# A change to a kernel

A Trainium2 kernel in Tile. Each change is traced through the code before it is run; then its result is given, and at the end why.

## The inputs

From the reference program:

~~~python
D_MODEL = 1024
BATCH = 1
SEQ = 512
DEPTH = 2
CHUNK = 64
N_A_LAYERS = DEPTH // 2
N_B_LAYERS = DEPTH - N_A_LAYERS
HEAD_DIM = 64
N_MIX_HEADS = (3 * D_MODEL // 4) // HEAD_DIM
D_MIX = N_MIX_HEADS * HEAD_DIM
N_MEM_HEADS = 4
D_MEMQ = D_MODEL - D_MIX
N_MEM = 256
LORA_W = 64
LORA_A = 64
LORA_V = 32
LORA_G = 128
LN_X_EPS = 64e-5
RMS_EPS = 1e-6
LEFT_CHUNKS = 8
BAND = (LEFT_CHUNKS + 1) * CHUNK
PAD_LEN = LEFT_CHUNKS * CHUNK
REL_CLIP = 256
REL_TABLE = CHUNK + REL_CLIP
D_FF = 256 * ((8 * D_MODEL // 3 + 255) // 256)
CONV_W = 3
kernel_name = 'hybrid_rwkv7_chunkattn_yoco_mem'
~~~

The reference program's inputs, by name, type and shape:

~~~text
x: float32 [1, 512, 1024]
mem: float32 [1, 256, 1024]
mem_norm: float32 [1024]
ln1: float32 [2, 1024]
ln2: float32 [2, 1024]
w_out: float32 [2, 1024, 1024]
w_mem_kv: float32 [2, 1024, 512]
ffn_in: float32 [2, 1024, 5632]
ffn_conv: float32 [2, 3, 2816]
ffn_conv_b: float32 [2, 2816]
ffn_out: float32 [2, 2816, 1024]
a_w_in: float32 [1, 1024, 2560]
a_mu_rkv: float32 [1, 3, 768]
a_mu_x: float32 [1, 3, 1024]
a_w0: float32 [1, 768]
a_w1: float32 [1, 1024, 64]
a_w2: float32 [1, 64, 768]
a_a0: float32 [1, 768]
a_a1: float32 [1, 1024, 64]
a_a2: float32 [1, 64, 768]
a_g1: float32 [1, 1024, 128]
a_g2: float32 [1, 128, 768]
a_k_k: float32 [1, 768]
a_k_a: float32 [1, 768]
a_r_k: float32 [1, 12, 64]
a_lnx_w: float32 [1, 768]
a_lnx_b: float32 [1, 768]
a_mu_v: float32 [0, 1024]
a_v0: float32 [0, 768]
a_v1: float32 [0, 1024, 32]
a_v2: float32 [0, 32, 768]
ln_kv: float32 [1024]
w_kv: float32 [1024, 1536]
b_w_in: float32 [1, 1024, 1024]
b_rel: float32 [1, 12, 320]
ln_f: float32 [1024]
~~~

## The kernel

This version passes the check below. Parts that the changes do not touch are left out, as marked.

~~~python
import math
from contextlib import ExitStack
import numpy as np
import concourse.bass as bass
import concourse.tile as tile
from concourse import mybir
from concourse._compat import with_exitstack
F32 = mybir.dt.float32
F32R = mybir.dt.float32r
AF = mybir.ActivationFunctionType
ALU = mybir.AluOpType
AX = mybir.AxisListType
I32 = mybir.dt.int32
PSUM = bass.MemoryType.PSUM
P = 128
S = 512
KD = 8
NPAIR = 6
NFF = 22
NMEM = 256
NCH = 8
RMS_EPS = 1e-6
LN_X_EPS = 64e-5
_VEC = [
# ... lines 25 to 32 left out
VOFF = {}
# ... lines 34 to 37 left out
NVEC = _o
_CST = [("ident", 128), ("ones_d", 2), ("blk1", 128), ("blkc", 128), ("hs1", 2), ("hsm", 2),
        ("m1", 128), ("i64", 64), ("x0", 256)]
COFF = {}
# ... lines 42 to 45 left out
NCST = _o
def _constants():
    f = np.float32
    c = np.zeros((P, NCST), f)
    def put(name, a):
        o, n = COFF[name]
        c[:, o:o + n] = a
    i = np.arange(P)
    same = (i[:, None] // 64) == (i[None, :] // 64)
# ... lines 55 to 67 left out
    return c
def weave(gens, tc=None):
    live = [[g[0], float(g[1]), 0.0, 0.0, g[2] if len(g) > 2 else 0, None] for g in gens]
    now = 0.0
    while live:
        free = [e for e in live if e[5] is None or e[5]()]
        ready = [e for e in free if e[3] <= now]
        if not ready:
            now = min(e[3] for e in free)
            continue
        e = min(ready, key=lambda x: (x[1] <= 0, x[2] / (x[1] or 1.0)))
        e[5] = None
        try:
            with tc.high_priority(e[4]) if e[4] else ExitStack():
                y = next(e[0])
        except StopIteration:
            live.remove(e)
            continue
        if callable(y):
            e[5] = y
            continue
        cost, wait = y if isinstance(y, tuple) else (y, 0)
        now += cost
        e[2] += cost
        e[3] = now + wait
@with_exitstack
def trunk_kernel(ctx, tc, A, out):
    nc = tc.nc
    PE, V, SC, GP = nc.tensor, nc.vector, nc.scalar, nc.gpsimd
    cp = ctx.enter_context(tc.tile_pool(name="cp", bufs=1))
    wp = ctx.enter_context(tc.tile_pool(name="wp", bufs=3))
    dp = ctx.enter_context(tc.tile_pool(name="dp", bufs=1, space=bass.MemoryType.DRAM))
    banks = {}
    def open_banks(stack, **n):
        for k, b in n.items():
            banks[k] = stack.enter_context(tc.tile_pool(name="ps" + k, bufs=b, space=PSUM))
    open_banks(ctx, D=2)
    cst = cp.tile([P, NCST], F32, name="cst")
    vec = cp.tile([P, NVEC], F32, name="vec")
    r1h = cp.tile([P, KD, S], F32R, name="r1h")
    r1l = cp.tile([P, KD, S], F32R, name="r1l")
    acc = cp.tile([P, S], F32, name="acc")
    rho = cp.tile([P, S], F32, name="rho")
    rc = cp.tile([P, 4], F32, name="rc")
    def C(name, lo=0, n=None):
        o, w = COFF[name]
        return cst[:, o + lo:o + lo + (w if n is None else n)]
    def Vc(name, i):
        return vec[:, VOFF[name][0] + i:VOFF[name][0] + i + 1]
    def ps_d(shape=(P, S)):
        return banks["D"].tile(list(shape), F32, name="psd", tag="psd")
    def ps_s(shape=(P, S)):
        return banks["S"].tile(list(shape), F32, name="pss", tag="pss")
    def ps_l(shape=(P, S)):
        return banks["L"].tile(list(shape), F32, name="psl", tag="psl")
    def ps_f():
        return banks["F"].tile([P, S], F32, name="psf", tag="psf")
    def ups():
        return ps_s((P, 8, 64))
    def open_tmp(stack, n):
        banks["tmp"] = stack.enter_context(tc.tile_pool(name="ep", bufs=n))
    def tmp(dt=F32, shape=(P, S)):
        return banks["tmp"].tile(list(shape), dt, name="tmp", tag="tmp")
    lo_on = [0]
    def split_w(raw, n, src=None):
        hi = wp.tile([P, 1024], F32R, name="whi", tag="whi")
        lo = wp.tile([P, 1024], F32R, name="wlo", tag="wlo")
        SC.copy(hi[:, :n], raw)
        if src is not None:
            SC.activation(lo[:, :n], raw, AF.Copy, scale=-1.0)
            GP.dma_start(lo[:, :n], src, accum_op=ALU.add)
        else:
            V.tensor_tensor(lo[:, :n], raw, hi[:, :n], op=ALU.subtract)
        return hi, lo
    def load_w(src, n=1024):
        raw = wp.tile([P, 1024], F32, name="wraw", tag="wraw", bufs=2)
        nc.sync.dma_start(raw[:, :n], src)
        return split_w(raw[:, :n], n, src if lo_on[0] else None)
    def mm3(ps, wh, wl, ah, al, start, stop):
        PE.matmul(ps, wh, ah, start=start, stop=False)
        PE.matmul(ps, wh, al, start=False, stop=False)
        PE.matmul(ps, wl, ah, start=False, stop=stop)
    K8 = list(range(8))
    def dense(ps, units, act, order=None, start=True, stop=True):
        ks = [(w, j, k) for w, kk in units for j, k in enumerate(kk)]
        if order is not None:
# ... lines 154 to 164 left out
    def run(g):
        for y in g:
            assert not callable(y) or y()
    def pair_of(h_, l_):
        return lambda k: (h_[:, k], l_[:, k])
    def split_to(h_, l_, src):
        SC.copy(h_, src)
        V.tensor_tensor(l_, src, h_, op=ALU.subtract)
    def rsqrt_small(pool, a, n):
        r = pool.tile([P, 8], F32, name="rsq", tag="rsq")
        q = pool.tile([P, 8], F32, name="rsq2", tag="rsq2")
        V.tensor_scalar(r[:, :n].bitcast(I32), a.bitcast(I32), -0.5, 1597463007.0, op0=ALU.mult, op1=ALU.add)
        for _ in range(3):
            V.tensor_tensor(q[:, :n], r[:, :n], r[:, :n], op=ALU.mult)
            V.scalar_tensor_tensor(q[:, :n], q[:, :n], -0.5, a, op0=ALU.mult, op1=ALU.mult)
            V.scalar_tensor_tensor(r[:, :n], q[:, :n], 1.5, r[:, :n], op0=ALU.add, op1=ALU.mult)
        return r
    def norm_tile(src, m, gain, h_, l_):
        sq = acc if m == 0 else tmp()
        SC.activation(sq[:], src, AF.Square)
        if m:
            V.tensor_tensor(acc[:], acc[:], sq[:], op=ALU.add)
        if gain is not None:
            scaled_split(src, m, gain, h_, l_)
    def scaled_split(src, m, gain, h_, l_):
        SC.activation(h_[:, m], src, AF.Copy, scale=Vc(gain, m))
        V.scalar_tensor_tensor(l_[:, m], src, Vc(gain, m), h_[:, m], op0=ALU.mult, op1=ALU.subtract)
    def norm_rho(acc_, rho_, n=4, rc_=None):
        ps = ps_s()
        for t in range(n):
            PE.matmul(ps[:, 2 * t:2 * t + 2], acc_[:, t * P:(t + 1) * P], C("ones_d"), start=True, stop=True)
        a = cp.tile([P, 8], F32, name="rha", tag="rha")
# ... lines 197 to 206 left out
    def mem_attention(l, score, cost, dst, pr_tile, pt_tile):
        prs, pts = {}, {}
        def rows(f, hh):
            st = cp.tile([P, 16], F32, name="mst", tag="mst", bufs=2)
# ... lines 211 to 227 left out
        def turn(f, hh):
            for kt in range(2):
                ps = ps_s()
                for qt in range(4):
                    o = (qt % 2) * 256 + kt * P
                    PE.transpose(ps[:, qt * P:(qt + 1) * P], prs[f, hh, qt // 2][:, o:o + P], C("ident"))
                yield 430
                t_ = pts[f, hh, kt] = pt_tile(f, hh, kt)
                SC.copy(t_, ps[:])
        def values(f):
            pso = ps_s()
            for kt in range(2):
                for hh in range(2):
                    hs = slice(hh * 64, hh * 64 + 64)
                    PE.matmul(pso[hs, :], vm[l][:, kt, (f * 2 + hh) * 64:(f * 2 + hh + 1) * 64], pts[f, hh, kt],
                              start=kt == 0, stop=kt == 1)
            yield 1720
            dst(f, pso)
# ... lines 246 to 255 left out
    def mem_cost(score):
        return 2 * (2 * (2 * score + 2 * 430) + 1720)
    def out_ahead(l, act, order, n, pre):
        for m in range(n):
            w = load_w(A["w_out"][l, m])
            ps = ps_d()
            pre.append((w, ps))
            yield from dense(ps[:], [(w, K8)], act, order=order, stop=False)
# ... lines 264 to 277 left out
    def ffn(l, hp, act, h_, l_, xT, after, last=None):
        f3h = hp.tile([P, NFF - 8, S], F32R, name="f3h")
        f3l = hp.tile([P, NFF - 8, S], F32R, name="f3l")
        def hid(j):
            return (h_[:, j], l_[:, j]) if j < 8 else (f3h[:, j - 8], f3l[:, j - 8])
# ... lines 283 to 312 left out
    HS = (top, bot)
    mid = ctx.enter_context(tc.tile_pool(name="mid", bufs=1))
    xT = mid.tile([P, KD, S], F32, name="xT")
# ... lines 316 to 321 left out
    lp = actx.enter_context(tc.tile_pool(name="lp", bufs=1))
    kmT0 = lp.tile([P, 2, NMEM], F32, name="kmT0")
    vm0 = lp.tile([P, 2, 256], F32, name="vm0")
    vm = {0: vm0}
    kv1 = dp.tile([2, P, 2, 256], F32, name="kv1", tag="kv1")
    gsh = lp.tile([P, S], F32R, name="gsh")
    gsl = lp.tile([P, S], F32R, name="gsl")
    zw = lp.tile([P, S], F32R, name="zw")
    E = lp.tile([P, NCH, 65], F32, name="E")
    Tts = [lp.tile([P, NCH, 64], F32, name=f"Tt{n_}") for n_ in range(3)]
    om = lp.tile([P, 18], F32, name="om")
    blk1 = lp.tile([P, P], F32R, name="blk1")
    zs = lp.tile([P, S], F32R, name="zs")
    kneg = lp.tile([P, 6], F32, name="kneg")
    oka, kah = (lp.tile([P, 6], F32, name=n_) for n_ in ("oka", "kah"))
    aw0h = lp.tile([P, 12], F32, name="aw0h")
    kp = actx.enter_context(tc.tile_pool(name="kp", bufs=1))
    def kt_(name, shape=(P, S), bufs=None, dt=F32):
        if bufs is None:
            return kp.tile(list(shape), dt, name=name, tag=name)
        return kp.tile(list(shape), dt, name=name, tag=name, bufs=bufs)
    def flat(t, n):
        return t[:].rearrange("p a b c -> p (a b c)").rearrange("p (m s) -> p m s", m=n)
    def bc8(ap):
        return ap.unsqueeze(1).to_broadcast([P, 8, 64])
    def lora_load(idx):
        raw = wp.tile([P, 1024], F32, name="wraw", tag="wraw", bufs=2)
        nc.sync.dma_start(raw[:], A["lora"][idx])
        return raw
    nc.sync.dma_start(vec, A["vec"])
    xs = [kt_("Lr", (P, 32, 32))[:].rearrange("p a b -> p (a b)").rearrange("p (m s) -> p m s", m=2),
          kt_("MQ", (P, 8, 128))[:].rearrange("p a b -> p (a b)").rearrange("p (m s) -> p m s", m=2)]
    xs += [flat(kt_("AR", (P, NCH, 2, 64), bufs=2), 2) for _ in range(2)]
    lraw = []
    for q in range(4):
        nc.sync.dma_start(xs[q], A["xT"][:, 2 * q:2 * q + 2])
        if q == 0:
            lraw.append(lora_load(0))
    nc.sync.dma_start(cst, A["cst"])
    lraw.append(lora_load(1))
    memT = [flat(kt_("VT", (P, 3, NCH, 64), bufs=2), 6)[:, 0:4] for _ in range(2)]
    for u in range(2):
        nc.sync.dma_start(memT[u], A["memT"][:, 4 * u:4 * u + 4])
    GP.memset(acc[:, 0:1], 0.0)
    SC.activation(acc[:, 0:1], acc[:, 0:1], AF.Tanh)
# ... lines 367 to 370 left out
    hact = pair_of(r1h, r1l)
    mh, ml = (flat(kt_("ML", (P, 2, NCH, 192), bufs=2), 12)[:, 0:8].bitcast(F32R) for _ in range(2))
    macc = kt_("W", (P, 8, 64))[:].rearrange("p c t -> p (c t)")
    acc2 = kt_("Rq", (P, 8, 64), bufs=2)[:].rearrange("p c t -> p (c t)")
    mrc = lp.tile([P, 4], F32, name="mrc")
    def lora_split(idx, raw):
        w = split_w(raw[:], 1024)
        mraw = xT[:, 3 * idx:3 * idx + 2].rearrange("p m s -> p (m s)")
        r3 = raw[:].rearrange("p (k f) -> p k f", k=8)
        m3 = mraw.rearrange("p (k f) -> p k f", k=8)
        for nm, lo, hi_ in ([("mux_w", 0, 64), ("mux_a", 64, 128)] if idx == 0 else [("mux_g", 0, 128)]):
            o, n = VOFF[nm]
            V.tensor_tensor(m3[:, :, lo:hi_], r3[:, :, lo:hi_],
                            vec[:, o:o + 8].unsqueeze(2).to_broadcast([P, 8, hi_ - lo]), op=ALU.mult)
        return w, split_w(mraw, 1024)
    for m in range(KD):
# ... lines 387 to 389 left out
    for m in range(KD):
        x_, e, a_ = xs[m // 2][:, m % 2], (V, GP)[m // 4], (acc[:], acc2)[m // 4]
        sq = a_ if m % 4 == 0 else tmp()[:]
        SC.activation(sq, x_, AF.Square)
        if m % 4:
            e.tensor_tensor(a_, a_, sq, op=ALU.add)
    V.tensor_tensor(acc[:], acc[:], acc2, op=ALU.add)
    norm_rho(acc, rho[:])
# ... lines 398 to 418 left out
    def lora_pair(idx, w, wm):
        pa, pb = ps_l(), ps_l()
        yield from dense(pa[:], [(w, K8)], hact)
        yield from dense(pb[:], [(wm, K8)], hact)
        b_ = tmp()
        V.tensor_tensor(b_[:], pb[:], rho[:], op=ALU.mult)
        z = tmp()
        V.tensor_tensor(z[:], pa[:], rho[:], op=ALU.mult)
        V.tensor_tensor(z[:], z[:], b_[:], op=ALU.subtract)
        V.tensor_tensor(z[:, 1:S], z[:, 1:S], b_[:, 0:S - 1], op=ALU.add)
        if idx == 0:
            SC.activation(z[0:64, :], z[0:64, :], AF.Tanh)
            SC.copy(zw[0:64, :], z[0:64, :])
            SC.copy(zs[64:128, :], z[64:128, :])
            V.tensor_tensor(zw[64:128, :], z[0:64, :], zw[0:64, :], op=ALU.subtract)
            V.tensor_tensor(zs[0:64, :], z[64:128, :], zs[64:128, :], op=ALU.subtract)
# ... lines 435 to 438 left out
    def mem_kv():
        for l in range(2):
# ... lines 441 to 447 left out
            for u in range(2):
                wh, wl = load_w(A["w_memv"][l, u])
                for j in range(4):
                    k = u * 4 + j
                    for t in range(2):
                        ws = slice(j * 256, (j + 1) * 256)
                        ts = slice(t * P, (t + 1) * P)
                        pt = ps[t][:, :256]
                        PE.matmul(pt, mh[:, k, ts], wh[:, ws], start=k == 0, stop=False)
# ... lines 457 to 461 left out
            if l:
                nc.sync.dma_start(kv1[0], km)
                nc.sync.dma_start(kv1[1], vm_)
    MEMKV_COST = 2 * (16 * 648 + 8 * 650) + 600
    def c3(ap):
        return ap.rearrange("p (c t) -> p c t", c=NCH)
    I64 = COFF["i64"][0]
    def head_rsqrt(sq, sel, fix, bank):
        ps = bank()
        for t in range(4):
            PE.matmul(ps[:, 2 * t:2 * t + 2], sq[:, t * P:(t + 1) * P], C(sel), start=True, stop=True)
        a = kt_("hra", (P, 8), bufs=2)
        fix(a[:], ps[:, 0:8])
        r = rsqrt_small(kp, a[:], 8)
        yield 700, 3000
        bc = tmp()
        V.tensor_copy(bc[:].rearrange("p (g c) -> p g c", c=64), r[:].unsqueeze(2).to_broadcast([P, 8, 64]))
        pt = bank()
        for t in range(4):
            PE.transpose(pt[:, t * P:(t + 1) * P], bc[:, t * P:(t + 1) * P], C("ident"))
        yield pt
    U = [(c, h, HS[h], HS[1 - h]) for c in range(NCH) for h in range(2)]
    MC = 16 * 80
    def prepare(i, T):
        T["w"] = load_w(A["wA"][i * 3 + 1])
        wa = kt_("wa", (P, 2, P))
        for h in range(2):
            nc.sync.dma_start(wa[HS[h]], A["wa2"][i].rearrange("p (a f) -> p a f", a=2))
        wah = kt_("wah", (P, 2, P), dt=F32R)
        wal = kt_("wal", (P, 2, P), dt=F32R)
        split_to(wah[:], wal[:], wa[:])
        pz = ps_s()
        pa = ps_s()
        PE.matmul(pz[:], wah[:, 0], zw[:], start=True, stop=False)
        PE.matmul(pa[:], wah[:, 1], zs[:], start=True, stop=False)
        PE.matmul(pz[:], wal[:, 0], zw[:], start=False, stop=True)
        PE.matmul(pa[:], wal[:, 1], zs[:], start=False, stop=True)
        yield 860
        sig = tmp()
# ... lines 501 to 504 left out
        def proj(j, nm, nxt):
            w = T.pop("w")
            if nxt is not None:
                T["w"] = load_w(A["wA"][i * 3 + nxt])
            ps = ps_d()
            yield from dense(ps[:], [(w, K8)], hact)
            p_ = tmp()
            V.tensor_tensor(p_[:], ps[:], rho[:], op=ALU.mult)
            d = vs[i % 2] if nm == "v" else kt_("krv", bufs=2)[:]
            SC.activation(d, p_[:], AF.Copy, scale=om[:, j * 6 + i:j * 6 + i + 1])
            V.scalar_tensor_tensor(d[:, 1:S], p_[:, 0:S - 1], Vc("mu_" + nm, i), d[:, 1:S], op0=ALU.mult, op1=ALU.add)
            T[nm] = d
        dE = kt_("dE", (P, NCH), bufs=3)
        Ei = kt_("Ei")
        KB = KBs[i % 2]
        AR = kt_("AR", (P, NCH, 2, 64), bufs=2)
        Tt = Tts[i % 3]
        bon = kt_("bon", bufs=3)
        kn = kt_("kn")
        kh = kt_("kh")
        def decay():
            cum = tmp()
            V.tensor_tensor_scan(cum[:], acc[:], sig[:], 0.0, op0=ALU.mult, op1=ALU.add)
            SC.activation(E[:, :, 1:65], c3(cum[:]), AF.Exp, scale=-math.exp(-0.5))
            SC.copy(dE[:], E[:, :, 64])
            SC.activation(Ei[:], cum[:], AF.Exp, scale=math.exp(-0.5))
            yield 0
        def keys():
# ... lines 533 to 535 left out
            SC.activation(sq[:], kn[:], AF.Square)
            hr = head_rsqrt(sq, "hs1", lambda o, p: V.tensor_scalar(o, p, 1e-24, None, op0=ALU.max), ps_s)
            yield next(hr)
            pr_ = next(hr)
            V.tensor_tensor(kn[:], kn[:], pr_[:], op=ALU.mult)
            V.tensor_tensor(AR[:, :, 0, :], c3(kn[:]), E[:, :, 0:64], op=ALU.mult)
            b = tmp()
            V.scalar_tensor_tensor(b[:], th[:], 1.0, kn[:], op0=ALU.add, op1=ALU.mult)
            V.scalar_tensor_tensor(KB[:, :, 1, :], c3(b[:]), -0.5, c3(Ei[:]), op0=ALU.mult, op1=ALU.mult)
            f = tmp()
            SC.activation(f[:], th[:], AF.Identity, scale=kah[:, i:i + 1], bias=oka[:, i:i + 1])
            V.tensor_tensor(kh[:], k, f[:], op=ALU.mult)
            V.tensor_tensor(KB[:, :, 0, :], c3(kh[:]), c3(Ei[:]), op=ALU.mult)
            yield 430
            psl = ups()
            for c, h, ap, vp in U:
                PE.matmul(psl[ap, c], AR[ap, c, 0], KB[ap, c, 1], start=True, stop=True)
            Lc = kt_("Lc", (P, NCH, 32))
            d1 = dp.tile([4, NCH, 32, 32], F32, name="d1", tag="d1", bufs=2)
            for u in range(4):
                rw = slice(u * 32, u * 32 + 32)
                SC.copy(Lc[rw], psl[rw, :, u % 2 * 32:u % 2 * 32 + 32])
                nc.sync.dma_start(d1[u].rearrange("c i s -> i c s"), Lc[rw])
            SC.copy(KB[:, :, 2, :], KB[:, :, 0, :])
            Lr = kt_("Lr", (P, 32, 32))
            for g in range(4):
                nc.sync.dma_start(Lr[g * 32:g * 32 + 32], d1[:].rearrange("u c i s -> (u c) i s"))
            X = kt_("Xs", (P, 8, 32))
            V.tensor_copy(X[:].rearrange("p m i -> p (m i)"), C("x0"))
            for q in range(31):
                k, n = q // 4 + 1, 31 - q
                L1 = Lr[:, q + 1:, q:q + 1]
                if k <= 2:
                    for m in range(k):
                        V.scalar_tensor_tensor(X[:, m, q + 1:], L1[:, :, 0], X[:, m, q:q + 1], X[:, m, q + 1:],
                                               op0=ALU.mult, op1=ALU.add)
                    continue
                u = kt_("Xu", (P, 80))
                uv = u[:, 0:k * n].rearrange("p (m i) -> p m i", i=n)
                V.tensor_tensor(uv, L1.rearrange("p i o -> p o i").to_broadcast([P, k, n]),
                                X[:, 0:k, q:q + 1].to_broadcast([P, k, n]), op=ALU.mult)
                V.tensor_tensor(X[:, 0:k, q + 1:], X[:, 0:k, q + 1:], uv, op=ALU.add)
            d2 = dp.tile([4, NCH, 8, 4, 32], F32, name="d2", tag="d2", bufs=2)
            for g in range(4):
                nc.sync.dma_start(d2[:, :, :, g, :].rearrange("u c m i -> (u c) m i"), X[g * 32:g * 32 + 32])
            for u in range(4):
                rw = slice(u * 32, u * 32 + 32)
                nc.sync.dma_start(Tt[rw, :, u % 2 * 32:u % 2 * 32 + 32], d2[u].rearrange("c m g i -> (m g) c i"))
            yield MC
        def bonus():
            r = T["r"]
            V.tensor_tensor(AR[:, :, 1, :], c3(r), E[:, :, 1:65], op=ALU.mult)
            rk = tmp()
            V.scalar_tensor_tensor(rk[:], r, Vc("r_k", i), kh[:], op0=ALU.mult, op1=ALU.mult)
            rkh, rkl = tmp(F32R), tmp(F32R)
            split_to(rkh[:], rkl[:], rk[:])
            yield 0
            pb = ps_s()
            PE.matmul(pb[:], blk1[:], rkh[:], start=True, stop=False)
            PE.matmul(pb[:], blk1[:], rkl[:], start=False, stop=True)
            T["pb"] = pb
            yield 430
        kk, bo = keys(), bonus()
        at = {1: decay(), 7: kk, 8: kk, 10: kk, 12: bo}
        for n, y in enumerate(chain(proj(1, "k", 0), proj(0, "r", 2), proj(2, "v", None))):
            yield y
            if n + 1 in at:
                y = next(at[n + 1])
                if y:
                    yield y
        yield 0, 1500
        yield next(bo)
        V.tensor_tensor(bon[:], T["pb"][:], T["v"], op=ALU.mult)
        T.update(KB=KB, AR=AR, dE=dE, bon=bon, Tt=Tt)
    PREP_COST = 24 * 648 + 860 + 700 + 430 + MC + 430
    def front(i, T):
        v, KB, AR, Tt = c3(T["v"]), T["KB"], T["AR"], T["Tt"]
        ML = kt_("ML", (P, 2, NCH, 192), bufs=2)
        for c4 in range(2):
            ps = [ps_s((P, 4, 128)) for _ in range(2)]
            for c in range(4):
                cc = c4 * 4 + c
                for h in range(2):
                    PE.matmul(ps[h][:, c], KB[HS[h], cc, 1 - h:3 - h].rearrange("p s t -> p (s t)"),
                              AR[HS[h], cc].rearrange("p s t -> p (s t)"), start=True, stop=True)
            for h in range(2):
                V.tensor_tensor(ML[:, h, c4 * 4:c4 * 4 + 4, 0:128], ps[h][:],
                                C("m1").unsqueeze(1).to_broadcast([P, 4, 128]), op=ALU.mult)
            yield 1000
        Rq = kt_("Rq", (P, 8, 64), bufs=2)
        SC.copy(Rq[:], AR[:, :, 1, :])
        VT = kt_("VT", (P, 3, NCH, 64), bufs=2)
        def rows_kb():
            ps = [ups(), ups()]
            for c in range(8):
                for h in range(2):
                    PE.transpose(ps[h][:, c], KB[HS[h], c, 1 - h:3 - h].rearrange("p s t -> p (s t)"),
                                 cst[HS[h], I64:I64 + 64])
            for h in range(2):
                SC.copy(ML[:, h, :, 128:192], ps[h][:])
        def rows_av():
            ps = [ups(), ups()]
            for c in range(8):
                for h in range(2):
                    PE.matmul(ps[h][HS[h], c], AR[HS[h], c, 0], cst[HS[h], I64:I64 + 64], start=True, stop=True)
                for h in range(2):
                    PE.matmul(ps[h][HS[1 - h], c], v[HS[h], c], C("blkc", h * 64, 64)[HS[h]], start=True, stop=True)
            for h in range(2):
                SC.copy(VT[:, h], ps[h][:])
        rows_av()
        yield 1000
        rows_kb()
        yield 800
        T.update(Rq=Rq, ML=ML, VT=VT)
    FRONT_COST = 2 * 1000 + 1000 + 800
    def own_tiles():
        return (kt_("W", (P, 8, 64)), kt_("MQ", (P, 8, 128)), kt_("X", (P, 8, 32)), kt_("Tl", (P, NCH, 32)),
                kt_("g2h", (P, P), dt=F32R), kt_("g2l", (P, P), dt=F32R), ps_l)
    def other_tiles():
        ar = kt_("AR", (P, NCH, 2, 64), bufs=2)[:].rearrange("p c s t -> p (c s t)")
        part = lambda o, n: ar[:, o:o + 8 * n].rearrange("p (c t) -> p c t", c=8)
        mq = kt_("Lr", (P, 32, 32))[:].rearrange("p a b -> p (a b)").rearrange("p (c t) -> p c t", c=8)
        g = kt_("Xs", (P, 2, P), dt=F32R)
        return part(0, 64), mq, part(512, 32), part(768, 32), g[:, 0], g[:, 1], ps_d
    def back(i, T, dst, tiles=own_tiles, go=None):
        Rq, dE, bon, ML, VT, Tt = (T[n] for n in ("Rq", "dE", "bon", "ML", "VT", "Tt"))
        W, MQ, X5, Tl, g2h, g2l, bank = tiles()
        g2 = tmp(F32, (P, P)) if go is not None else kt_("g2", (P, P))
        nc.sync.dma_start(g2, A["g2"][i])
        split_to(g2h[:], g2l[:], g2[:])
        for lo in (slice(0, 32), slice(64, 96)):
            V.transpose(Tl[lo], Tt[lo, :, 0:32])
        ps = ups()
        for c, h, ap, vp in U:
            lo, hi_ = slice(h * 64, h * 64 + 32), slice(h * 64 + 32, h * 64 + 64)
            PE.matmul(ps[hi_, c, 0:32], ML[lo, h, c, 32:64], Tl[lo, c], start=True, stop=True,
                      tile_position=(h * 64, h * 64 + 32))
        for h in range(2):
            hi_ = slice(h * 64 + 32, h * 64 + 64)
            SC.copy(X5[hi_], ps[hi_, :, 0:32])
        yield 650
        ps = ups()
        for c, h, ap, vp in U:
            PE.matmul(ps[ap, c], ML[vp, h, c, 0:64], VT[vp, h, c], start=True, stop=True)
        SC.copy(VT[:, 2], ps[:])
        yield MC
        ps = ups()
        for c, h, ap, vp in U:
            lo, hi_ = slice(h * 64, h * 64 + 32), slice(h * 64 + 32, h * 64 + 64)
            PE.matmul(ps[lo, c, 0:32], X5[hi_, c], Tt[hi_, c, 32:64], start=True, stop=True,
                      tile_position=(h * 64 + 32, h * 64))
        for h in range(2):
            lo = slice(h * 64, h * 64 + 32)
            SC.copy(Tt[lo, :, 32:64], ps[lo, :, 0:32])
        yield 650, 400
        for c4 in (slice(0, 4), slice(4, 8)):
            ps = ps_s((P, 4, 2, 64))
            for c in range(c4.start, c4.stop):
                for h in range(2):
                    PE.matmul(ps[HS[h], c % 4], Tt[HS[h], c], VT[HS[h], h:3:2 - h, c], start=True, stop=True)
            SC.copy(W[:, c4], ps[:, :, 0])
            for h in range(2):
                SC.copy(VT[HS[h], h, c4], ps[HS[h], :, 1])
            yield 1100
        G, St = VT[:, 2], W
        yield 0, 300
        for c4 in (slice(0, 4), slice(4, 8)):
            ps = ps_s((P, 4, 128))
            for c in range(c4.start, c4.stop):
                for h in range(2):
                    PE.matmul(ps[HS[h], c % 4], W[HS[h], c], ML[HS[h], h, c, 64:192], start=True, stop=True)
            V.tensor_tensor(MQ[:, c4, 64:128], ps[:, :, 64:128], C("i64").unsqueeze(1).to_broadcast([P, 4, 64]), op=ALU.add)
            V.tensor_tensor(MQ[:, c4, 0:64], ps[:, :, 0:64], Rq[:, c4], op=ALU.add)
            yield 1100
        psg = ups()
        for c, h, ap, vp in U:
            PE.matmul(psg[ap, c], ML[:, h, c, 128:192], VT[:, h, c], start=True, stop=True)
        V.tensor_tensor(G, psg[:], dE[:].unsqueeze(2).to_broadcast([P, NCH, 64]), op=ALU.mult)
        SC.copy(St[:, 1], G[:, 0])
        yield MC
        psc = bank((P, 8, 64))
        psy = bank((P, 8, 64))
        for c in range(8):
            for h in range(2):
                PE.matmul(psy[HS[h], c], VT[:, h, c], ML[:, h, c, 64:128], start=c == 0, stop=False)
        yield 1700
        for c in range(8):
            if 0 < c < 7:
                for h in range(2):
                    PE.matmul(psc[HS[h], c], MQ[HS[h], c, 64:128], St[HS[h], c], start=True, stop=True)
                V.scalar_tensor_tensor(St[:, c + 1], psc[:, c], dE[:, c:c + 1], G[:, c], op0=ALU.mult, op1=ALU.add)
                yield 150
            if c:
                for h in range(2):
                    PE.matmul(psy[HS[h], c], St[HS[h], c], MQ[HS[h], c, 0:64], start=False, stop=c == 7)
                yield 150, (600 if c < 7 else 0)
        yc = tmp()
        SC.copy(yc[:], psy[:].rearrange("p c t -> p (c t)"))
        T["state"] = True
        sq = tmp()
        SC.activation(sq[:], yc[:], AF.Square)
        yield 0, 1700
        hr = head_rsqrt(sq, "hsm", lambda o, p: V.tensor_scalar(o, p, LN_X_EPS, None, op0=ALU.add), ps_s)
        yield next(hr)
        pr_ = next(hr)
        if go is not None:
            yield go
        pg = ps_s() if i == NPAIR - 1 else ps_l()
        mm3(pg[:], g2h[:], g2l[:], gsh[:], gsl[:], True, True)
        V.tensor_tensor(yc[:], yc[:], pr_[:], op=ALU.mult)
        SC.activation(yc[:], yc[:], AF.Identity, scale=Vc("lnx_w", i), bias=Vc("lnx_b", i))
# ... lines 747 to 749 left out
    BACK_COST = 2 * 650 + 2 * MC + 4 * 1100 + 1700 + 6 * 150 + 7 * 150 + 700 + 1080
    mixd = dp.tile([4, P, S], F32, name="mixd", tag="mixd")
    def dst_mix(i, yc, pg):
        V.tensor_tensor(yc[:], yc[:], pg[:], op=ALU.mult)
        if i < 4:
            nc.sync.dma_start(mixd[i], yc[:])
        else:
            split_to(r1h[:, i], r1l[:, i], yc[:])
    def q_mem(src, act, qm):
        for f in range(2):
            w = load_w(src(f))
            ps = ps_d()
            yield from dense(ps[:], [(w, K8)], act)
            V.scalar_tensor_tensor(qm[f], ps[:], 0.125, rho[:], op0=ALU.mult, op1=ALU.mult)
    def dst_mem(f, pso):
        SC.copy(r1h[:, 6 + f], pso[:])
        V.tensor_tensor(r1l[:, 6 + f], pso[:], r1h[:, 6 + f], op=ALU.subtract)
    def flush_mix():
        for m in range(4):
            t_ = tmp()
            nc.sync.dma_start(t_[:], mixd[m])
            split_to(r1h[:, m], r1l[:, m], t_[:])
            yield 1
    def chain(*gs_):
        for g in gs_:
            yield from g
    def lora_one():
        yield from lora_pair(1, *lora_split(1, lraw[1]))
    run(lora_pair(0, *lw))
    Ts = [{} for _ in range(NPAIR)]
    first = prepare(0, Ts[0])
    for _ in range(3):
        next(first)
    norm_rho(macc[:, :NMEM], macc[:, NMEM:], 2, mrc)
    weave([(first, .981 * PREP_COST), (chain(lora_one(), mem_kv()), 16 * 648 + MEMKV_COST)])
    act1 = hact
    pre = []
    lo_on[0] = 1
    for st_ in range(NPAIR - 1):
        gens = [(front(st_, Ts[st_]), 1.069 * FRONT_COST), (prepare(st_ + 1, Ts[st_ + 1]), .971 * PREP_COST)]
        if st_ > 0:
            gens.insert(0, (back(st_ - 1, Ts[st_ - 1], dst_mix), 1.003 * BACK_COST))
        weave(gens, tc)
    qmA = [kt_("kn")[:], kt_("kh")[:]]
    ptA = [xT[:, 0], xT[:, 1], xT[:, 2], E[:].rearrange("p c t -> p (c t)")[:, :S]]
    prA = [kt_("a"), kt_("Ei")]
    def score_a(ps, f, hh, qc):
        PE.matmul(ps, qmA[f][HS[hh], qc], kmT0[HS[hh], f], start=True, stop=True)
    mA = mem_attention(0, score_a, 860, dst_mem, lambda hh, q2: prA[q2] if hh else kt_("krv", bufs=2),
                       lambda f, hh, kt: ptA[hh * 2 + kt])
    over = set()
    def told(g, n):
        yield from g
        over.add(n)
    AHEAD = [0, 1, 2, 3, 6, 7, 4]
    NA = 4
    w5 = {}
    def ahead():
        yield lambda: "mem" in over and "back" in over
        raw = tmp(F32, (P, NA, P))
        for m in range(NA):
            if m == 2:
                yield lambda: "state" in Ts[NPAIR - 1]
            w = load_w(A["w_out"][0, m])
            if m == 0:
                nc.sync.dma_start(raw[:], A["w_out"][0, 0:NA, :, 5 * P:6 * P].rearrange("m p f -> p m f"))
                for u in range(0, KD, 2):
                    nc.sync.dma_start(xT[:, u:u + 2], A["xT"][:, u:u + 2])
            ps = (ps_l if m < 2 else ps_d)()
            pre.append(ps)
            yield from dense(ps[:], [(w, K8)], act1, order=AHEAD, stop=False)
            if m == 0:
                w5["h"], w5["l"] = (kt_(n_, (P, NA, P), dt=F32R) for n_ in ("a", "Ei"))
                split_to(w5["h"][:], w5["l"][:], raw[:])
    def later(ns):
        yield 0, ns
    a_, b_ = NPAIR - 2, NPAIR - 1
    weave([(told(back(a_, Ts[a_], dst_mix), "back"), 1.5 * BACK_COST),
           (chain(front(b_, Ts[b_]), later(25000), back(b_, Ts[b_], dst_mix, other_tiles, lambda: "back" in over)),
            1.5 * (FRONT_COST + BACK_COST)),
           (told(chain(q_mem(lambda f: A["wA"][18 + f], hact, qmA), flush_mix(), mA), "mem"),
            16 * 648 + mem_cost(860)),
           (ahead(), 0)], tc)
    for m in (2, 3, 0, 1):
        mm3(pre[m][:], w5["h"][:, m], w5["l"][:, m], r1h[:, 5], r1l[:, 5], False, True)
        V.tensor_tensor(xT[:, m], xT[:, m], pre[m][:], op=ALU.add)
    lo_on[0] = 0
    actx.close()
    mid = ctx.enter_context(tc.tile_pool(name="mid2", bufs=1))
    r2h = mid.tile([P, KD, S], F32R, name="r2h")
    r2l = mid.tile([P, KD, S], F32R, name="r2l")
# ... lines 841 to 846 left out
    with fctx:
        hp = fctx.enter_context(tc.tile_pool(name="hpA", bufs=1))
        ffn(0, hp, act2, r1h, r1l, xT, lambda m: norm_tile(xT[:, m], m, "ln1_1", r2h, r2l))
        norm_rho(acc, rho[:], 4, rc)
    with ExitStack() as bctx:
        open_banks(bctx, S=6)
        open_tmp(bctx, 4)
        bp = bctx.enter_context(tc.tile_pool(name="bp", bufs=1))
        ap_ = bctx.enter_context(tc.tile_pool(name="ap", bufs=2))
        mixb = dp.tile([KD, P, S], F32, name="mixb", tag="mixb")
        kmT1, vm1 = (bp.tile([P, 2, 256], F32, name=n_) for n_ in ("kmT1", "vm1"))
        vm[1] = vm1
        nc.sync.dma_start(kmT1, kv1[0])
        nc.sync.dma_start(vm1, kv1[1])
        def put_aside(m, src):
            t_ = tmp()
            SC.copy(t_[:], src)
            nc.sync.dma_start(mixb[m], t_[:])
        def take_back(*ms):
            for m in ms:
                yield lambda: (m if m < 4 else f"m{m - 6}") in done
                t_ = tmp()
                nc.sync.dma_start(t_[:], mixb[m])
                split_to(r2h[:, m], r2l[:, m], t_[:])
                yield 1
# ... lines 872 to 874 left out
        LAG = 3
        UNITS = [0, 1, "m0", "m1", 2, 3, 4, 5]
        def after_unit(i, n):
            at = UNITS.index(i) - n
            return lambda: at < 0 or UNITS[at] in done
        def q_proj(i, T, unit=None):
            yield after_unit(i if unit is None else unit, 3)
            w = load_w(A["wB"][i])
            ps = ps_d()
            yield from dense(ps[:], [(w, K8)], act2)
            q = tmp()
            V.scalar_tensor_tensor(q[:], ps[:], 0.125, rho[:], op0=ALU.mult, op1=ALU.mult)
            qs = ap_.tile([P, 2, S], F32R, name="qs", tag="qs", bufs=3)
            for h in range(2):
                SC.copy(qs[HS[h], h], q[HS[h]])
                V.tensor_tensor(qs[HS[1 - h], h], q[HS[h]], qs[HS[h], h], op=ALU.subtract)
            T["q"] = qs
        def k_proj(i, T):
# ... lines 893 to 898 left out
            ks = ap_.tile([P, 2, S], F32R, name="ks", tag="ks")
            kl = ap_.tile([P, 2, S], F32R, name="kl", tag="kl")
            for h in range(2):
                SC.copy(ks[HS[h], h], k_[HS[h]])
                SC.copy(ks[HS[1 - h], h], k_[HS[h]])
                for rows_ in HS:
                    V.tensor_tensor(kl[rows_, h], k_[HS[h]], ks[HS[h], h], op=ALU.subtract)
            T["k"] = ks, kl
        vS = {}
        def v_proj(g):
            yield lambda: g < 2 or 2 * g - 3 in done
            vS[g] = ap_.tile([P, 4, 256], F32, name="vS", tag="vS")
            wv = [load_w(A["w_kvv"][g, u]) for u in range(2)]
            for t2 in range(2):
                pp_ = ps_d()
                for t in (2 * t2, 2 * t2 + 1):
                    pt = pp_[:, (t % 2) * 256:(t % 2) * 256 + 256]
                    ts = slice(t * P, (t + 1) * P)
                    for k in range(8):
                        wh, wl = wv[k // 4]
                        ws = slice((k % 4) * 256, (k % 4 + 1) * 256)
                        PE.matmul(pt, r1h[:, k, ts], wh[:, ws], start=k == 0, stop=False)
                        PE.matmul(pt, r1l[:, k, ts], wh[:, ws], start=False, stop=False)
# ... lines 922 to 924 left out
        def attention(i, T):
            yield lambda: "k" in T and i // 2 in vS
            qs, (ks, kl) = T["q"], T["k"]
            big = [ap_.tile([P, S], F32, name="big", tag="big", bufs=3) for hh in range(2)]
            for hh in range(2):
                nc.sync.dma_start(big[hh], A["rel"][i][:, hh])
                GP.memset(big[hh][0:64, 448:512], -1e30)
            pts = [ap_.tile([P, 4, S], F32, name="ptT", tag="ptT", bufs=3) for hh in range(2)]
            sbs = {}
            def rows(hh, qt):
                n = (qt + 1) * P
                st = ap_.tile([P, 4], F32, name="st", tag="st", bufs=6)
                ps = ps_s()
                qc = slice(qt * P, (qt + 1) * P)
                PE.matmul(ps[:, :n], qs[:, hh, qc], ks[:, hh, :n], start=True, stop=False)
                PE.matmul(ps[:, :n], qs[:, hh, qc], kl[:, hh, :n], start=False, stop=True)
                yield n * 0.94
                sb = sbs[hh, qt] = ap_.tile([P, S], F32, name="sb", tag="sb", bufs=4)
# ... lines 943 to 947 left out
            def turn(hh, qt):
                n = (qt + 1) * P
                pst_ = ps_s()
                for kt in range(qt + 1):
                    PE.transpose(pst_[:, kt * P:(kt + 1) * P], sbs[hh, qt][:, kt * P:(kt + 1) * P], C("ident"))
                yield n * 0.85
                SC.copy(pts[hh][:, 0:qt + 1, qt * P:(qt + 1) * P], pst_[:, :n].rearrange("p (a b) -> p a b", b=P))
            us = [(hh, qt) for qt in range(4) for hh in range(2)]
            for n, u in enumerate(us):
# ... lines 957 to 962 left out
            for kt in range(4):
                for hh in range(2):
                    PE.matmul(pso[HS[hh], kt * P:], vS[i // 2][:, kt, (i % 2 * 2 + hh) * 64:(i % 2 * 2 + hh + 1) * 64],
                              pts[hh][:, kt, kt * P:], start=kt == 0, stop=kt == 3)
            yield 2300
# ... lines 968 to 970 left out
            else:
                SC.copy(r2h[:, i], pso[:])
                V.tensor_tensor(r2l[:, i], pso[:], r2h[:, i], op=ALU.subtract)
        ATT_COST = 2 * 1280 * 1.7 + 2300
        Tb = [{} for _ in range(NPAIR)]
        qk = lambda i: [q_proj(i, Tb[i]), k_proj(i, Tb[i])]
        run(chain(*qk(0), v_proj(0)))
        ptB = {}
        def pt_tile(f, hh, kt):
            if f not in ptB:
                ptB[f] = ap_.tile([P, 4, S], F32, name="ptT", tag="ptT", bufs=3)
            return ptB[f][:, hh * 2 + kt]
        Tm = [{}, {}]
        def mem_qk(f):
            yield from q_proj(6 + f, Tm[f], f"m{f}")
            yield after_unit(f"m{f}", 2)
            ks = ap_.tile([P, 2, S], F32R, name="ks", tag="ks")
            kl = ap_.tile([P, 2, S], F32R, name="kl", tag="kl")
            for h in range(2):
                SC.copy(ks[HS[h], h, :NMEM], kmT1[HS[h], f])
                SC.copy(ks[HS[1 - h], h, :NMEM], kmT1[HS[h], f])
                for rows_ in HS:
                    V.tensor_tensor(kl[rows_, h, :NMEM], kmT1[HS[h], f], ks[HS[h], h, :NMEM], op=ALU.subtract)
            Tm[f]["k"] = ks, kl
        def score_b(ps, f, hh, qc):
            ks, kl = Tm[f]["k"]
            PE.matmul(ps, Tm[f]["q"][:, hh, qc], ks[:, hh, :NMEM], start=True, stop=False)
            PE.matmul(ps, Tm[f]["q"][:, hh, qc], kl[:, hh, :NMEM], start=False, stop=True)
        def dst_memb(f, pso):
            put_aside(6 + f, pso[:])
            done.add(f"m{f}")
        def wait_for(c):
            yield c
        memB = mem_attention(1, score_b, 430, dst_memb,
                             lambda hh, q2: ap_.tile([P, S], F32, name="sb", tag="sb", bufs=4), pt_tile)
        pre = []
        att = [attention(i, Tb[i]) for i in range(NPAIR)]
        weave([(chain(*att[:2], wait_for(lambda: "k" in Tm[1]), memB, *att[2:]), NPAIR * ATT_COST + mem_cost(430)),
               (chain(*qk(1), mem_qk(0), mem_qk(1), v_proj(1), *qk(2), *qk(3), v_proj(2), q_proj(4, Tb[4]),
                      q_proj(5, Tb[5]), k_proj(4, Tb[4]), take_back(0, 1, 2, 6, 7), k_proj(5, Tb[5]), take_back(3),
                      out_ahead(1, act2, [0, 1, 2, 6, 7, 3], 2, pre)),
                1.05 * (6 * 16 * 648 + 2 * 32 * 324 + 12 * 648))])
    with ExitStack() as fctx:
        open_banks(fctx, S=2, F=4)
        open_tmp(fctx, 6)
        hp = fctx.enter_context(tc.tile_pool(name="hpB", bufs=1))
        out_proj(1, act2, "ln2_1", r1h, r1l, xT, [0, 1, 2, 6, 7, 3, 4, 5], pre, [0, 1, 2, 6, 7, 3])
        norm_rho(acc, rho[:])
        def after(m):
            norm_tile(xT[:, m], m, None, None, None)
            SC.activation(xT[:, m], xT[:, m], AF.Copy, scale=Vc("ln_f", m))
        def finish(us, hid):
            m = KD - 1
            hts = (slice(0, 256), slice(256, 512))
            def half(u):
                ps = pss[u] = ps_d((P, 256))
                yield from dense(ps[:], us, lambda k: tuple(t[:, hts[u]] for t in hid(k)))
            def store(u):
# ... lines 1029 to 1038 left out
                for g in range(0, KD, 4):
                    o = wp.tile([P, 1024], F32, name="wraw", tag="wraw", bufs=2)
# ... lines 1041 to 1049 left out
def _wtile(w, nf=P):
    nk = w.shape[0] // P
    nm = w.shape[1] // nf
    return np.ascontiguousarray(w.reshape(nk, P, nm, nf).transpose(2, 1, 0, 3).reshape(nm, P, nk * nf))
def _vtile(w):
    n = w.shape[1] // 256
    return np.ascontiguousarray(w.reshape(2, 4, P, n, 256).transpose(3, 0, 2, 1, 4).reshape(n, 2, P, 1024))
def _cols(v):
    return v.reshape(-1, P).T
def layout(i):
    g = {k: np.asarray(v) for k, v in i.items()}
    A = {}
# ... lines 1062 to 1099 left out
def kernel(**inputs):
# ... lines 1101 to 1104 left out
    A = layout(inputs)
    nc = _bacc.Bacc("TRN2", target_bir_lowering=False, num_devices=1)
    arrays, aps = {}, {}
    for name, a in A.items():
        arrays[f"in_{name}_dram"] = a
        aps[name] = nc.dram_tensor(f"in_{name}_dram", a.shape, _mybir.dt.from_np(a.dtype), kind="ExternalInput").ap()
    out = nc.dram_tensor("out_0_dram", (P, KD, S), F32, kind="ExternalOutput").ap()
# ... lines 1112 to 1117 left out
~~~

## The check

Each version is built for the chip and then run in the instruction-level simulator with its race detector on. The run must end, and the outputs must be finite and agree with the reference within bounds. A version can fail by a data race, a semaphore race, a deadlock, NaN or inf, wrong values, a read of memory that it has not written, or a refusal by the build. The simulator fills memory that was never written with NaN and refuses most reads of bytes that still belong to an earlier tile. Tile gives a tile its slot at its first write; tiles of one tag take their slots in the order in which the code first writes them, while other ready work may be reordered; a deadlock over slots is found when the kernel is built.

## Change 1, to the kernel above

~~~diff
--- before.py
+++ after.py
@@ -547,41 +547,8 @@
             V.tensor_tensor(kh[:], k, f[:], op=ALU.mult)
             V.tensor_tensor(KB[:, :, 0, :], c3(kh[:]), c3(Ei[:]), op=ALU.mult)
             yield 430
-            psl = ups()
-            for c, h, ap, vp in U:
-                PE.matmul(psl[ap, c], AR[ap, c, 0], KB[ap, c, 1], start=True, stop=True)
-            Lc = kt_("Lc", (P, NCH, 32))
-            d1 = dp.tile([4, NCH, 32, 32], F32, name="d1", tag="d1", bufs=2)
-            for u in range(4):
-                rw = slice(u * 32, u * 32 + 32)
-                SC.copy(Lc[rw], psl[rw, :, u % 2 * 32:u % 2 * 32 + 32])
-                nc.sync.dma_start(d1[u].rearrange("c i s -> i c s"), Lc[rw])
             SC.copy(KB[:, :, 2, :], KB[:, :, 0, :])
-            Lr = kt_("Lr", (P, 32, 32))
-            for g in range(4):
-                nc.sync.dma_start(Lr[g * 32:g * 32 + 32], d1[:].rearrange("u c i s -> (u c) i s"))
-            X = kt_("Xs", (P, 8, 32))
-            V.tensor_copy(X[:].rearrange("p m i -> p (m i)"), C("x0"))
-            for q in range(31):
-                k, n = q // 4 + 1, 31 - q
-                L1 = Lr[:, q + 1:, q:q + 1]
-                if k <= 2:
-                    for m in range(k):
-                        V.scalar_tensor_tensor(X[:, m, q + 1:], L1[:, :, 0], X[:, m, q:q + 1], X[:, m, q + 1:],
-                                               op0=ALU.mult, op1=ALU.add)
-                    continue
-                u = kt_("Xu", (P, 80))
-                uv = u[:, 0:k * n].rearrange("p (m i) -> p m i", i=n)
-                V.tensor_tensor(uv, L1.rearrange("p i o -> p o i").to_broadcast([P, k, n]),
-                                X[:, 0:k, q:q + 1].to_broadcast([P, k, n]), op=ALU.mult)
-                V.tensor_tensor(X[:, 0:k, q + 1:], X[:, 0:k, q + 1:], uv, op=ALU.add)
-            d2 = dp.tile([4, NCH, 8, 4, 32], F32, name="d2", tag="d2", bufs=2)
-            for g in range(4):
-                nc.sync.dma_start(d2[:, :, :, g, :].rearrange("u c m i -> (u c) m i"), X[g * 32:g * 32 + 32])
-            for u in range(4):
-                rw = slice(u * 32, u * 32 + 32)
-                nc.sync.dma_start(Tt[rw, :, u % 2 * 32:u % 2 * 32 + 32], d2[u].rearrange("c m g i -> (m g) c i"))
-            yield MC
+            yield 0
         def bonus():
             r = T["r"]
             V.tensor_tensor(AR[:, :, 1, :], c3(r), E[:, :, 1:65], op=ALU.mult)
@@ -607,7 +574,7 @@
         yield next(bo)
         V.tensor_tensor(bon[:], T["pb"][:], T["v"], op=ALU.mult)
         T.update(KB=KB, AR=AR, dE=dE, bon=bon, Tt=Tt)
-    PREP_COST = 24 * 648 + 860 + 700 + 430 + MC + 430
+    PREP_COST = 24 * 648 + 860 + 700 + 430 + 430
     def front(i, T):
         v, KB, AR, Tt = c3(T["v"]), T["KB"], T["AR"], T["Tt"]
         ML = kt_("ML", (P, 2, NCH, 192), bufs=2)
@@ -615,13 +582,22 @@
             ps = [ps_s((P, 4, 128)) for _ in range(2)]
             for c in range(4):
                 cc = c4 * 4 + c
-                for h in range(2):
-                    PE.matmul(ps[h][:, c], KB[HS[h], cc, 1 - h:3 - h].rearrange("p s t -> p (s t)"),
-                              AR[HS[h], cc].rearrange("p s t -> p (s t)"), start=True, stop=True)
+                for d in range(2):
+                    for h in range(2):
+                        PE.matmul(ps[h][HS[h ^ d], c], KB[HS[h], cc, 1 - d],
+                                  AR[HS[h], cc].rearrange("p s t -> p (s t)"), start=True, stop=True)
             for h in range(2):
                 V.tensor_tensor(ML[:, h, c4 * 4:c4 * 4 + 4, 0:128], ps[h][:],
                                 C("m1").unsqueeze(1).to_broadcast([P, 4, 128]), op=ALU.mult)
-            yield 1000
+            yield 900
+        d1 = dp.tile([4, NCH, 32, 32], F32, name="d1", tag="d1", bufs=2)
+        for u in range(4):
+            nc.sync.dma_start(d1[u].rearrange("c s t -> s c t"),
+                              ML[u * 32:u * 32 + 32, u // 2, :, u % 2 * 32:u % 2 * 32 + 32])
+        Lr = kt_("Lr", (P, 32, 32))
+        for g in range(4):
+            nc.sync.dma_start(Lr[g * 32:g * 32 + 32], d1[:].rearrange("u c s t -> (u c) s t"))
+        T["Lr"] = Lr
         Rq = kt_("Rq", (P, 8, 64), bufs=2)
         SC.copy(Rq[:], AR[:, :, 1, :])
         VT = kt_("VT", (P, 3, NCH, 64), bufs=2)
@@ -647,7 +623,35 @@
         rows_kb()
         yield 800
         T.update(Rq=Rq, ML=ML, VT=VT)
-    FRONT_COST = 2 * 1000 + 1000 + 800
+    FRONT_COST = 2 * 900 + 1000 + 800
+    def inverse(T, wait, ns):
+        yield lambda: "Lr" in T
+        Lr, Tt = T["Lr"], T["Tt"]
+        yield 0, wait
+        X = kt_("Xs", (P, 8, 32))
+        V.tensor_copy(X[:].rearrange("p m i -> p (m i)"), C("x0"))
+        for q in range(31):
+            k, n = q // 4 + 1, 31 - q
+            L1 = Lr[:, q:q + 1, q + 1:]
+            if k <= 2:
+                for m in range(k):
+                    V.scalar_tensor_tensor(X[:, m, q + 1:], L1[:, 0, :], X[:, m, q:q + 1], X[:, m, q + 1:],
+                                           op0=ALU.mult, op1=ALU.add)
+                yield 0, ns
+                continue
+            u = kt_("Xu", (P, 80))
+            uv = u[:, 0:k * n].rearrange("p (m i) -> p m i", i=n)
+            V.tensor_tensor(uv, L1.to_broadcast([P, k, n]),
+                            X[:, 0:k, q:q + 1].to_broadcast([P, k, n]), op=ALU.mult)
+            V.tensor_tensor(X[:, 0:k, q + 1:], X[:, 0:k, q + 1:], uv, op=ALU.add)
+            yield 0, ns
+        d2 = dp.tile([4, NCH, 8, 4, 32], F32, name="d2", tag="d2", bufs=2)
+        for g in range(4):
+            nc.sync.dma_start(d2[:, :, :, g, :].rearrange("u c m i -> (u c) m i"), X[g * 32:g * 32 + 32])
+        for u in range(4):
+            rw = slice(u * 32, u * 32 + 32)
+            nc.sync.dma_start(Tt[rw, :, u % 2 * 32:u % 2 * 32 + 32], d2[u].rearrange("c m g i -> (m g) c i"))
+        T["inv"] = True
     def own_tiles():
         return (kt_("W", (P, 8, 64)), kt_("MQ", (P, 8, 128)), kt_("X", (P, 8, 32)), kt_("Tl", (P, NCH, 32)),
                 kt_("g2h", (P, P), dt=F32R), kt_("g2l", (P, P), dt=F32R), ps_l)
@@ -663,6 +667,12 @@
         g2 = tmp(F32, (P, P)) if go is not None else kt_("g2", (P, P))
         nc.sync.dma_start(g2, A["g2"][i])
         split_to(g2h[:], g2l[:], g2[:])
+        ps = ups()
+        for c, h, ap, vp in U:
+            PE.matmul(ps[ap, c], ML[vp, h, c, 0:64], VT[vp, h, c], start=True, stop=True)
+        SC.copy(VT[:, 2], ps[:])
+        yield MC
+        yield lambda: "inv" in T
         for lo in (slice(0, 32), slice(64, 96)):
             V.transpose(Tl[lo], Tt[lo, :, 0:32])
         ps = ups()
@@ -673,12 +683,7 @@
         for h in range(2):
             hi_ = slice(h * 64 + 32, h * 64 + 64)
             SC.copy(X5[hi_], ps[hi_, :, 0:32])
-        yield 650
-        ps = ups()
-        for c, h, ap, vp in U:
-            PE.matmul(ps[ap, c], ML[vp, h, c, 0:64], VT[vp, h, c], start=True, stop=True)
-        SC.copy(VT[:, 2], ps[:])
-        yield MC
+        yield 650, 600
         ps = ups()
         for c, h, ap, vp in U:
             lo, hi_ = slice(h * 64, h * 64 + 32), slice(h * 64 + 32, h * 64 + 64)
@@ -786,7 +791,7 @@
     pre = []
     lo_on[0] = 1
     for st_ in range(NPAIR - 1):
-        gens = [(front(st_, Ts[st_]), 1.069 * FRONT_COST), (prepare(st_ + 1, Ts[st_ + 1]), .971 * PREP_COST)]
+        gens = [(inverse(Ts[st_], 9000, 500), 1.0), (front(st_, Ts[st_]), 2 * FRONT_COST), (prepare(st_ + 1, Ts[st_ + 1]), .971 * PREP_COST)]
         if st_ > 0:
             gens.insert(0, (back(st_ - 1, Ts[st_ - 1], dst_mix), 1.003 * BACK_COST))
         weave(gens, tc)
@@ -824,8 +829,9 @@
     def later(ns):
         yield 0, ns
     a_, b_ = NPAIR - 2, NPAIR - 1
-    weave([(told(back(a_, Ts[a_], dst_mix), "back"), 1.5 * BACK_COST),
-           (chain(front(b_, Ts[b_]), later(25000), back(b_, Ts[b_], dst_mix, other_tiles, lambda: "back" in over)),
+    weave([(inverse(Ts[b_], 9000, 420), 1.0),
+           (told(back(a_, Ts[a_], dst_mix), "back"), 1.5 * BACK_COST),
+           (chain(front(b_, Ts[b_]), back(b_, Ts[b_], dst_mix, other_tiles, lambda: "back" in over)),
             1.5 * (FRONT_COST + BACK_COST)),
            (told(chain(q_mem(lambda f: A["wA"][18 + f], hact, qmA), flush_mix(), mA), "mem"),
             16 * 648 + mem_cost(860)),
~~~

### Trace

1. Hunks in order.
- `keys`: drops `psl`, `Lc`, the `d1`/`Lr` DMAs, the `X` solve and the `d2` to `Tt` DMAs. It keeps the copy to `KB[:, :, 2, :]` and yields 0.
- `PREP_COST`: loses `MC`.
- `front`: each 128-row matmul becomes two 64-row ones into `ps[h][HS[h ^ d], c]`. `d1` is filled from `ML`, `Lr` (tag "Lr", one slot) is loaded, and `T["Lr"]` is set. Yields become 900.
- `inverse`: a new generator using tags "Xs" and "Xu" (one slot each) and `d2`; it writes `Tt` and sets `T["inv"]`.
- `back`: the `VT[:, 2]` product moves ahead, then comes a gate on "inv".
- Stage loop: adds `inverse(Ts[st_], 9000, 500)`.
- Last weave: adds `inverse(Ts[b_], 9000, 420)` and drops `later(25000)`.

2. Do the split matmuls give the old rows? For h=0 the old `KB[..., 1:3]` put slot 1 on rows 0-63 and slot 2, a copy of slot 0, on rows 64-127. New: d=0 uses slot 1 into `HS[0]`, d=1 uses slot 0 into `HS[1]`. For h=1 the old `0:2` put slot 0 on rows 0-63 and slot 1 on rows 64-127. New: d=0 is slot 1 into `HS[1]`, d=1 is slot 0 into `HS[0]`. The contents are equal.

3. Do row tiles share a bank? Row tile h writes only `ps[h]`, and each `ps_s` tile has its own bank. The two d values are different column tiles. For two TensorE writes, the Trainium skill's PSUM page forbids only different row tiles of one tiling mode in one bank x quadrant. Each product is a single `start=True` matmul with no accumulation, so clearing bits harms nothing.

4. Is `d1` the transpose of what was stored before? The old `Lc` held row i of `AR` against column s of `KB`. `ML[s, h, c, t]` has s on partitions. For u=0 the source is rows 0-31, h=0, columns 0:32; for u=3 it is rows 96-127, h=1, columns 32:64. Both are diagonal blocks of the slot-1 product. `Lr[:, q:q+1, q+1:]` therefore replaces `Lr[:, q+1:, q:q+1]`. At q=0 it is [P,1,31]; at q=15, k=4 and n=16, broadcast to [P,4,16]; at q=30, k=8 and n=1. Only t > s is used. `m1` is built in left-out lines, but `back` already uses the same masked product at `ML[lo, h, c, 32:64]` with the solve's sign convention.

5. Do `keys` and `prepare` still line up? `kk` is advanced at 7, 8 and 10: the head yield, 430, then 0. `if y` swallows the 0. `AR`, `KB` and the slot-2 copy needed by `rows_kb` remain.

6. Who writes `Tt` before it is read in the stage loop? `weave` returns only when every generator is finished, so `inverse(Ts[0])` ends in weave 0 and `back(0)` runs in weave 1. `Tts[i % 3]` separates three pairs. `Lr` is rewritten by the next `front` in a later weave, after all its readers. `own_tiles` uses tag "X", not "Xs". These weaves stand. The moved product reads `ML` and `VT`, both written by `front`, and writes `VT[:, 2]` before the later readers.

7. The last weave runs `front(5)`, `inverse(Ts[5])` and `back(5, other_tiles)` together. `other_tiles` has `g = kt_("Xs", (P, 2, P), dt=F32R)`, and `inverse` has `X = kt_("Xs", (P, 8, 32))`. Both use tag "Xs", with `bufs=1` from `kp`. Which is written first in code order? `back` calls `tiles()` and at once runs `split_to(g2h[:], g2l[:], g2[:])`, before its first yield and before `yield lambda: "inv" in T`. `inverse` writes `X` only after "Lr" appears and 9000 more units of `now`.

8. Weave arithmetic. `MC` is 1280, `BACK_COST` 13690 and `FRONT_COST` 3600. Weights are `back(4)` 20535, the front/back chain 25935, and mem 16*648 + 13760 = 24128. The yields inside `dense` are left out; 648 is taken from the cost constants.
- `inverse` yields its lambda.
- `back(4)` 1280, now 1280; chain 900, now 2180; mem twice, now 3476; chain 900, now 4376; mem, now 5024.
- `back(4)` passes its gate (set in the previous weave) and yields 650, now 5674.
- The chain, at 1800/25935 = .069, stores `T["Lr"]` and yields 1000, now 6674.
- `inverse` at ratio 0 runs next and yields 0, 9000: it wakes at 15674.
- mem 7322, `back(4)` 7972, mem 8620; chain (.108) yields 800, now 9420; `back(4)` 10520, mem 11168; chain (.139) ends `front` and enters `back(5)`.

So `back(5)` begins near 11168, about 4500 before `inverse` wakes. A different granularity in `dense` shifts this, likely not by enough to change the order. The removed `later(25000)` was the delay between the end of `front` and this entry.

9. Can the slot of `g` be freed before `X` needs it? Its last reader is `mm3(pg[:], g2h[:], g2l[:], gsh[:], gsl[:], True, True)` near the end of `back(5)`. Could the scheduler pull that matmul forward, as its inputs are early? For `i == NPAIR - 1`, `pg = ps_s()`, tag "pss". Tiles of one tag are first written in code order, so `pg` comes after the earlier "pss" tile of `back(5)` whose matmul reads `Tl`. `Tl` comes from `V.transpose(Tl[lo], Tt[lo, :, 0:32])`. The code traces that after "inv", so it depends on the DMAs `Tt[rw, ...] <- d2[u]`, which come from `X`.

10. The cycle: the first write of `X` waits for the "Xs" slot held by `g`; `g` is released after `mm3`; `mm3` writes `pg`, which follows the matmul on `Tl`; `Tl` needs `Tt`, which needs `X`. In the Python weave nothing stalls, because `inverse` still traces its instructions and sets "inv". The cycle therefore lies in the emitted instructions, where slot allocation meets it.

11. Remaining: does tag "Lr" do the same through `mq`? The handle is created early, but its first write is `MQ[:, c4, 64:128]`, after the gate and after every read of `Lr` in `inverse`. It closes. The `other_tiles` "AR" part is first written as `Tl`, when `AR` of pair 4 has no reader left and slot two is available.

12. Weighing: the arithmetic of the transposed solve and the split matmuls holds. The one fault is the single "Xs" slot in the last weave, taken by `g2h`/`g2l` ahead of the solve that its own release depends on. It follows from code order with a wide margin and does not hang on timing in the simulator. The forecast is a slot deadlock reported when the kernel is built.

Verdict before the run: it deadlocks (chance of passing: 5 in 100).

### Result

The version deadlocked.

~~~text
DeadlockException: Deadlock detected!
Tile Xs_3989 (needed by I-3990, InstTensorCopy from kernel.py::632) is waiting for a slot of tag 'Xs' (without tag= or offset=, a tile's tag is its name) of pool 'kp' (bufs=1); all of that tag's slots are held by Xs_3925.
Tile whi_4796 (needed by I-4798, InstTensorCopy from kernel.py::135) is waiting for a slot of tag 'whi' (without tag= or offset=, a tile's tag is its name) of pool 'wp' (bufs=3); all of that tag's slots are held by whi_4612, whi_4660, whi_4759.
Tile wraw_4868 (needed by I-4869, InstDMACopy from kernel.py::144) is waiting for a slot of tag 'wraw' (without tag= or offset=, a tile's tag is its name) of pool 'wp' (bufs=2); all of that tag's slots are held by wraw_4794, wraw_4831.
If the tiles on a line above must be live at the same time, raise bufs= for their tag or give some of them another tag.
  line 1118, in kernel: with _tile.TileContext(nc) as tc:
~~~

## Trying a fix

Steps 7 to 10 found it: `Xs_3989`, needed by I-3990 at line 632, is `X`; `Xs_3925` is `g` of `other_tiles`. The whi and wraw lines are likely queued behind. `g` must first be written after the "inv" gate; moving its split there needs no extra space.

~~~diff
--- before.py
+++ after.py
@@ -664,8 +664,4 @@
     def back(i, T, dst, tiles=own_tiles, go=None):
         Rq, dE, bon, ML, VT, Tt = (T[n] for n in ("Rq", "dE", "bon", "ML", "VT", "Tt"))
-        W, MQ, X5, Tl, g2h, g2l, bank = tiles()
-        g2 = tmp(F32, (P, P)) if go is not None else kt_("g2", (P, P))
-        nc.sync.dma_start(g2, A["g2"][i])
-        split_to(g2h[:], g2l[:], g2[:])
         ps = ups()
         for c, h, ap, vp in U:
@@ -674,4 +670,8 @@
         yield MC
         yield lambda: "inv" in T
+        W, MQ, X5, Tl, g2h, g2l, bank = tiles()
+        g2 = tmp(F32, (P, P)) if go is not None else kt_("g2", (P, P))
+        nc.sync.dma_start(g2, A["g2"][i])
+        split_to(g2h[:], g2l[:], g2[:])
         for lo in (slice(0, 32), slice(64, 96)):
             V.transpose(Tl[lo], Tt[lo, :, 0:32])
~~~

"inv" is set after the last reads of `X` and `Lr` are traced, so `g` and `mq` take their slots after them, and the solve waits on nothing in `back(5)`. No earlier line of `back` uses the moved tiles. The remaining risk is the missing `later(25000)`: another order of "tmp", "psd" or "psl" first writes could close a second cycle. The solve's 31 waits should still put those after `q_mem`, so a pass is likely. Chance of passing: 85 in 100.

The patched version passed the check.

The patched version passed, so the late write of `g` removes the cycle, and the dropped `later(25000)` makes no second one when the kernel is built; the patched version was not run on a chip. The patch cures the fault for the check and keeps the whole change. It gives up the `g2` load and split ahead of the gate. A tag of its own for `g` is another place to mend, untested here.

## Why change 1 failed

The deciding rule comes from the stated check: within one tag, slots go to tiles in the code order of their first writes. The gate `"inv" in T` orders only what is traced after it, and the write of `g` stood above it. Before the change, `prepare` solved pair 5 a weave earlier, so `X` and its readers came before `g` in code order.

On a chip. The build stops while the instructions are being ordered, so no program exists and nothing reaches a chip.

The trace in hindsight. The forecast was right, by the real cause. Steps 7 to 10 decided it. Recounting the weave with 648 per yield of `dense` gives 13690, 3600, 20535, 25935 and 24128, entry into `back(5)` at 11168 and waking at 15674, a gap of 4506.

Step 8 took 648 per yield of the partly left-out `dense`; the message's holder and waiter fit the resulting order. Step 4 leaned on the left-out `m1`. The patched version's pass bears out the transposed solve, the split matmuls and the "Lr" and "AR" reuse together, for the simulator only.

To carry over. When a computation is moved into a generator that runs beside others, list every tag it shares with them, and check which tile is first written in code order and whether that holder's last reader depends on the waiter's result. A gate protects only the writes placed after it.
